# A change to a kernel

A Trainium2 kernel in Tile. Each change is traced through the code before it is run; then its result is given, and at the end why.

## The inputs

From the reference program:

~~~python
D_MODEL = 1024
BATCH = 1
SEQ = 1024
DEPTH = 1
GRID_W = 64
NA_HEAD_DIM = 64
NA_WIDTH = D_MODEL // 2
NA_HEADS = NA_WIDTH // NA_HEAD_DIM
NA_KH = 8
NA_KW = 16
GLA_HEADS = 4
GLA_VAL_WIDTH = D_MODEL - NA_WIDTH
GLA_DV = GLA_VAL_WIDTH // GLA_HEADS
GLA_DK = GLA_DV // 2
GLA_KEY_WIDTH = GLA_HEADS * GLA_DK
GLA_GATE_RANK = 16
GLA_GATE_NORM = 16.0
GLA_CHUNK = 64
D_MIX = NA_WIDTH + GLA_VAL_WIDTH
D_FF = 4 * D_MODEL
IN_SPLITS = [NA_WIDTH, NA_WIDTH, NA_WIDTH,
             GLA_KEY_WIDTH, GLA_KEY_WIDTH, GLA_VAL_WIDTH, GLA_VAL_WIDTH,
             GLA_GATE_RANK, GLA_GATE_RANK]
D_IN = sum(IN_SPLITS)
EPS = 1e-6
kernel_name = "hybrid_natten_gla_encoder_block"
_drawn_inputs = setup_inputs
def setup_inputs(seed: int = 0) -> dict:
    key = jax.random.key(seed)
    ks = jax.random.split(key, 16)
    nrm = lambda k, shape, s: jax.random.normal(k, shape, jnp.float32) * s
    L = DEPTH
    return {
        "x": nrm(ks[0], (BATCH, SEQ, D_MODEL), 1.0),
        "ln_mix_g": 1.0 + nrm(ks[1], (L, D_MODEL), 0.02),
        "w_in": nrm(ks[2], (L, D_MODEL, D_IN), D_MODEL ** -0.5),
        "na_rpb": nrm(ks[3], (L, NA_HEADS, 2 * NA_KH - 1, 2 * NA_KW - 1), 0.02),
        "gla_gate_up_fwd": nrm(ks[4], (L, GLA_GATE_RANK, GLA_KEY_WIDTH), GLA_GATE_RANK ** -0.5),
        "gla_gate_bias_fwd": nrm(ks[5], (L, GLA_KEY_WIDTH), 0.1),
        "gla_gate_up_bwd": nrm(ks[6], (L, GLA_GATE_RANK, GLA_KEY_WIDTH), GLA_GATE_RANK ** -0.5),
        "gla_gate_bias_bwd": nrm(ks[7], (L, GLA_KEY_WIDTH), 0.1),
        "gla_norm_g": 1.0 + nrm(ks[8], (L, GLA_DV), 0.02),
        "w_out": nrm(ks[9], (L, D_MIX, D_MODEL), D_MIX ** -0.5),
        "ln_ff_g": 1.0 + nrm(ks[10], (L, D_MODEL), 0.02),
        "w_ff1": nrm(ks[11], (L, D_MODEL, D_FF), D_MODEL ** -0.5),
        "w_ff2": nrm(ks[12], (L, D_FF, D_MODEL), D_FF ** -0.5),
        "ln_final_g": 1.0 + nrm(ks[13], (D_MODEL,), 0.02),
    }
def setup_inputs(seed=0):
    import zlib
    import numpy as np
    out = dict(_drawn_inputs(seed))
    spreads = {}
    factors = {'ln_mix_g': 2.951,
     'na_rpb': 41.136,
     'gla_gate_bias_fwd': 4.035,
     'gla_gate_bias_bwd': 4.263,
     'gla_norm_g': 6.445,
     'ln_ff_g': 10.278,
     'ln_final_g': 7.498}
    for name, (base, spread) in spreads.items():
        noise = np.random.default_rng([zlib.crc32(name.encode()), seed]).standard_normal(out[name].shape)
        drawn = base * np.exp(spread * noise) if base else spread * noise
        out[name] = __import__('jax').numpy.asarray(drawn.astype(out[name].dtype))
    for name, factor in factors.items():
        out[name] = (out[name] * factor).astype(out[name].dtype)
    return out
~~~

## The kernel

This version passes the check below. Lines that stand in the diff are not repeated here, as marked.

~~~python
from contextlib import ExitStack
import numpy as np
import concourse.bass as bass
import concourse.tile as tile
from concourse import mybir
from concourse._compat import with_exitstack
from concourse.masks import make_identity
F32 = mybir.dt.float32
F32R = mybir.dt.float32r
U32 = mybir.dt.uint32
AF = mybir.ActivationFunctionType
ALU = mybir.AluOpType
PSUM = bass.MemoryType.PSUM
DRAM = bass.MemoryType.DRAM
P = 128
D = 1024
T = 1024
H = 512
NK = D // P
ROWS, COLS = 16, 64
NB = 8
CW = 8
NH = 8
GH = 4
CH = 64
NCH = T // CH
FF = 4096
FCH = 4
EPS = 1e-6
LNSH = 2.0 ** -44
NEG = -1.0e36
@with_exitstack
def block_kernel(ctx, tc, xT, g_mix, w_in, w_z, rpb, na_mask, gu, gb, g_gla, sel_f, sel_b,
                 rst, w_out, g_ff, w1, w2, g_fin, out):
    nc = tc.nc
    V, S, PE, DMA, G = nc.vector, nc.scalar, nc.tensor, nc.sync, nc.gpsimd
    L = "left"
    R = "right"
    pool = lambda name, side, bufs=1: tc.tile_pool(name=name, bufs=bufs, side=side)
    ps = ctx.enter_context(tc.tile_pool(name="ps", bufs=2, space=PSUM))
    dr = ctx.enter_context(tc.tile_pool(name="dr", bufs=1, space=DRAM))
    cst = ctx.enter_context(pool("cst", L))
    stg = ctx.enter_context(pool("stg", L, 2))
    def bank(tag, name):
        return ps.tile([P, H], F32, tag=tag, name=name)
    ident = cst.tile([P, P], F32, tag="ident", name="ident")
    make_identity(nc, ident)
    ones = cst.tile([P, P], F32, tag="ones", name="ones")
    V.memset(ones, 1.0)
    gmix = cst.tile([P, NK], F32, tag="gmix", name="gmix")
    gff = cst.tile([P, NK], F32, tag="gff", name="gff")
# ... lines 52 to 88 stand in the diff
    yg_pool = ctx.enter_context(ExitStack())
    yg_p = yg_pool.enter_context(pool("yg", L))
    yg = [yg_p.tile([P, T], F32, tag=f"yg{h}", name=f"yg{h}") for h in range(GH)]
    n_stack = ExitStack()
# ... lines 93 to 179 stand in the diff
                S.copy(vt[:, hf * 4:(hf + 1) * 4, :], tb.rearrange("p (a b) -> p a b", a=4))
            proj(4 + h, ev)
        def gla_r(h):
# ... lines 183 to 236 stand in the diff
            for hf in range(2):
                cb = [bank("s", f"c{h}_{hf}_{i}") for i in range(2)]
                for i in range(8):
                    n = hf * 8 + i
                    o = 64 * (n % 2)
                    PE.matmul(cb[n % 2][:, (i // 2) * P:(i // 2 + 1) * P],
                              kt[o:o + 64, n // 2, :], vtok[h][o:o + 64, n // 2, :],
                              start=True, stop=True)
                for par in range(2):
                    src = cb[par].rearrange("p (a b) -> p a b", a=4)
                    n0 = hf * 8 + par
                    k = 4 if n0 + 7 < NCH else 3
                    S.copy(st[0:64, n0 + 1:n0 + 2 * k:2, :], src[0:64, 0:k, :])
                    k = 0 if n0 > 0 else 1
                    S.copy(st[64:128, n0 - 1 + 2 * k:n0 + 6:2, :], src[64:128, k:4, :])
            for i in range(1, NCH - 1):
                V.scalar_tensor_tensor(st[0:64, i + 1, :], st[0:64, i, :], dec[0:64, i:i + 1],
                                       st[0:64, i + 1, :], op0=ALU.mult, op1=ALU.add)
                j = NCH - 1 - i
                V.scalar_tensor_tensor(st[64:128, j - 1, :], st[64:128, j, :], dec[64:128, j:j + 1],
                                       st[64:128, j - 1, :], op0=ALU.mult, op1=ALU.add)
            for hf in range(2):
                ob = bank("o", f"o{h}_{hf}")
                a = [bank("s", f"a{h}_{hf}_{i}") for i in range(2)]
                for i in range(4):
                    j = hf * 4 + i
                    for dr_ in range(2):
                        o = 64 * dr_
# ... lines 265 to 272 stand in the diff
                              start=i == 0, stop=False, skip_group_check=True)
                for i in range(8):
                    n = hf * 8 + i
                    PE.matmul(ob[:, i * CH:(i + 1) * CH], st[:, n, :], qD[:, n * CH:(n + 1) * CH],
                              start=False, stop=i == 7, skip_group_check=True)
                c = slice(hf * H, (hf + 1) * H)
                sq = gp.tile([P, H], F32, tag="g0", name="osq", bufs=2)
# ... lines 280 to 319 stand in the diff
                V.scalar_tensor_tensor(bt[:, i, :], bt[:, i, :], 8.0, msk, op0=ALU.mult, op1=ALU.add)
            return bt
        for p in range(NH // 2):
            def perm(t, hf):
                return t.rearrange("p (b r c) -> p b r c", b=NB, r=ROWS)[:, :, hf * 8:(hf + 1) * 8, :]
            def nat(d):
                return d.rearrange("p (r b c) -> p b r c", r=8, b=NB)
            parts = []
            for nm, blk in (("q", 12 + p), ("k", 16 + p)):
# ... lines 329 to 342 stand in the diff
                    j = 4 * g + i
                    PE.transpose(tb[:, i * P:(i + 1) * P], vT[:, j * P:(j + 1) * P], ident)
                src = tb.rearrange("p (a h d) -> p a h d", a=4, h=2)
                hi = vhl[:, 4 * g:4 * g + 4, :, 0:64]
                S.copy(hi, src)
                V.tensor_tensor(vhl[:, 4 * g:4 * g + 4, :, 64:128], src, hi.bitcast(F32), op=ALU.subtract)
            bt = bias_for(p)
            pt = [[ap.tile([P, 3, 3, P], F32R, tag=f"pt{i}{j}", name=f"pt{p}{i}{j}") for j in range(2)]
                  for i in range(2)]
            ob = {}
            def pv(i, kt):
                q0, q1 = max(kt - 1, 0), min(kt + 1, NB - 1)
                for part in range(2):
                    for bk in range(q0 // 4, q1 // 4 + 1):
                        a, b = max(q0, 4 * bk), min(q1, 4 * bk + 3)
                        new = (i, bk) not in ob
                        if new:
                            ob[i, bk] = bank("o", f"no{p}_{i}_{bk}")
                        PE.matmul(ob[i, bk][:, (a % 4) * P:(b % 4 + 1) * P],
                                  vhl[:, kt, i, :],
                                  pt[i][part][:, kt % 3, a - kt + 1:b - kt + 2, :],
                                  start=new, stop=part == 1 and kt == min(4 * bk + 4, NB - 1),
                                  skip_group_check=True)
            def evac_o(i, bk):
                o = ob[i, bk]
                tmp = ap.tile([64, H], F32, tag="otmp", name="otmp")
                S.copy(tmp, o[64:128, :])
                dst = yn[p][i * 64:(i + 1) * 64, :].rearrange("p (r b c) -> p b r c", r=ROWS, b=NB)
                pr = lambda t: t.rearrange("p (b r c) -> p b r c", b=4, r=ROWS)
                V.tensor_tensor(dst[:, 4 * bk:4 * bk + 4], pr(o[0:64, :]), pr(tmp), op=ALU.add)
            for b in range(NB):
                k0, k1 = max(b - 1, 0), min(b + 1, NB - 1)
                nk = k1 - k0 + 1
                n = nk * P
                boff = 384 if b == 0 else 640 if b == NB - 1 else 0
                sc = [bank("s", f"sc{p}_{b}_{i}") for i in range(2)]
                for j, (a, k) in enumerate(((qh, kh), (qh, kl), (ql, kh))):
                    for i in range(2):
                        o = slice(i * 64, (i + 1) * 64)
                        PE.matmul(sc[i][:, :n], a[o, b * P:(b + 1) * P], k[o, k0 * P:(k1 + 1) * P],
                                  start=j == 0, stop=j == 2)
                sm = ap.tile([P, 2, 3], F32, tag="sm", name="sm", bufs=4)
                for i in range(2):
                    x = ap.tile([P, 384], F32, tag="x", name="xsc", bufs=4)
                    V.tensor_tensor_reduce(x[:, :n], sc[i][:, :n], bt[:, i, boff:boff + n], -0.125, 3.0e38,
                                           op0=ALU.add, op1=ALU.min, accum_out=sm[:, i, 0:1])
                    S.activation(x[:, :n], x[:, :n], AF.Exp, scale=-1.0, bias=sm[:, i, 0:1],
                                 accum_out=sm[:, i, 1:2])
                    V.reciprocal(sm[:, i, 2:3], sm[:, i, 1:2])
                    V.tensor_scalar(x[:, :n], x[:, :n], sm[:, i, 2:3], None, op0=ALU.mult)
                    tb = bank("t", f"pt{p}_{b}_{i}")
                    for j in range(nk):
                        PE.transpose(tb[:, j * P:(j + 1) * P], x[:, j * P:(j + 1) * P], ident)
                    runs = []
                    for j in range(nk):
                        kt = k0 + j
                        off = (kt % 3) * 3 + b - kt + 1
                        if runs and runs[-1][1] + 2 == off:
                            runs[-1][1] = off
                            runs[-1][3] += 1
                        else:
                            runs.append([off, off, j, 1])
                    flat = [t.rearrange("p a b c -> p (a b) c") for t in pt[i]]
                    for o0, o1, j, m in runs:
                        src = tb[:, j * P:(j + m) * P].rearrange("p (a b) -> p a b", a=m)
                        hi = flat[0][:, o0:o1 + 1:2, :]
                        S.copy(hi, src)
                        V.tensor_tensor(flat[1][:, o0:o1 + 1:2, :], src, hi.bitcast(F32), op=ALU.subtract)
                    done = [b - 1] if b < NB - 1 else [b - 1, b]
                    for kt in done:
                        if kt >= 0:
                            pv(i, kt)
                            if kt == 4:
# ... lines 416 to 458 stand in the diff
        us = {}
        def ff1(c):
            for j in range(FCH):
                wh, wl = weights(w1[c * FCH + j])
                uh = up.tile([P, T], F32R, tag="uh", name="uh", bufs=2 * FCH)
                ul = up.tile([P, T], F32R, tag="ul", name="ul", bufs=2 * FCH)
                us[c, j] = (uh, ul)
# ... lines 466 to 513 stand in the diff
    col = lambda g: np.ascontiguousarray(np.asarray(g).reshape(NK, P).T)
    def blocks(w):
        n = w.shape[1] // P
        return np.ascontiguousarray(
            w.reshape(NK, P, n, P).transpose(2, 1, 0, 3).reshape(n, P, D))
    w = np.asarray(w_in)[0]
    order = np.concatenate([np.arange(1536, 3072), np.arange(0, 1536)])
# ... lines 521 to 528 stand in the diff
                         np.asarray(gla_gate_bias_bwd)[0].reshape(GH, 64).T], axis=0)
    qr, qc = np.divmod(np.arange(P), CW)
    r0 = np.clip(qr - 4, 0, ROWS - 8)
    kr, kc = np.divmod(np.arange(P), CW)
    rowok = (kr[None] >= r0[:, None]) & (kr[None] < r0[:, None] + 8)
    msk = np.zeros((P, 7, P), bool)
    for s, (dl, lo, hi) in enumerate([(0, qc, qc + 16), (1, qc, qc + 16), (2, qc, qc + 16),
                                      (1, 8 + 0 * qc, 24 + 0 * qc), (2, 8 + 0 * qc, 24 + 0 * qc),
                                      (0, 0 * qc, 16 + 0 * qc), (1, 0 * qc, 16 + 0 * qc)]):
        j = 8 * dl + kc[None]
        msk[:, s] = rowok & (j >= lo[:, None]) & (j < hi[:, None])
    tok = np.arange(P)
# ... lines 541 to 547 stand in the diff
    return dict(
        xT=np.ascontiguousarray(np.asarray(x)[0].T.reshape(NK, P, T).transpose(1, 0, 2)),
        g_mix=col(ln_mix_g),
        w_in=blocks(w[:, order]),
# ... lines 552 to 561 stand in the diff
        w2=np.ascontiguousarray(w2b.reshape(nchunk * NK // 2, P, D)),
        g_fin=col(ln_final_g),
    )
_ORDER = ["xT", "g_mix", "w_in", "w_z", "rpb", "na_mask", "gu", "gb", "g_gla", "sel_f", "sel_b",
          "rst", "w_out", "g_ff", "w1", "w2", "g_fin"]
def kernel(**inputs):
    import concourse.bacc as _bacc
    from concourse.bass_utils import run_bass_kernel_spmd as _run
    host = _layout(**inputs)
    nc = _bacc.Bacc("TRN2", target_bir_lowering=False, num_devices=1)
    arrays, args = {}, []
    for name in _ORDER:
        a = host[name]
        arrays[f"in_{name}"] = a
        args.append(nc.dram_tensor(f"in_{name}", a.shape, mybir.dt.from_np(a.dtype),
                                   kind="ExternalInput").ap())
    args.append(nc.dram_tensor("out_0", (P, NK, T), F32, kind="ExternalOutput").ap())
    with tile.TileContext(nc) as tc:
        block_kernel(tc, *args)
    r = _run(nc, [arrays], core_ids=[0])
    got = r.results[0]["out_0"]
    return np.ascontiguousarray(got.transpose(2, 1, 0).reshape(1, T, D))
~~~

## The check

Each version is built for the chip and then run in the instruction-level simulator with its race detector on. The run must end, and the outputs must be finite and agree with the reference within bounds. A version can fail by a data race, a semaphore race, a deadlock, NaN or inf, wrong values, a read of memory that it has not written, or a refusal by the build. The simulator fills memory that was never written with NaN and refuses most reads of bytes that still belong to an earlier tile. Tile gives a tile its slot at its first write; tiles of one tag take their slots in the order in which the code first writes them, while other ready work may be reordered; a deadlock over slots is found when the kernel is built. The race detector takes semaphore waits and drains, with what follows from them, as order. Queue order serves between TensorE's matmuls and transposes, except in the row-tile case below; on another engine it does not order a compute instruction's write after an earlier compute instruction's read, whatever the distance. It also counts as data races, when nothing orders them, two engines on one PSUM bank and 32-partition quadrant, reads included; two matmuls from different row tiles of one tiling mode into one bank and quadrant; and two Pool instructions in which different Q7 cores both read or both write the same 16 partitions, the cores being counted from each operand's start partition. A wait on an engine's compute instruction covers its earlier compute instructions. Most reads of SBUF or PSUM bytes last written under another tensor's name are refused, padding included.

## Change 1, to the kernel above

~~~diff
--- before.py
+++ after.py
@@ -52,37 +52,45 @@
     gfin = cst.tile([P, NK], F32, tag="gfin", name="gfin")
     ggla = cst.tile([P, 1], F32, tag="ggla", name="ggla")
     gbs = cst.tile([P, GH], F32, tag="gbs", name="gbs")
-    for t, a in ((gmix, g_mix), (gff, g_ff), (gfin, g_fin), (ggla, g_gla), (gbs, gb)):
+    S.dma_start(gmix, g_mix)
+    for t, a in ((gff, g_ff), (gfin, g_fin), (ggla, g_gla), (gbs, gb)):
         G.dma_start(t, a)
+    gbn = cst.tile([P, GH], F32, tag="gbn", name="gbn")
+    G.tensor_scalar(gbn, gbs, -1.0, None, op0=ALU.mult)
     epsb = cst.tile([P, 1], F32, tag="epsb", name="epsb")
     V.memset(epsb, EPS * LNSH)
+    epsn = cst.tile([P, 1], F32, tag="epsn", name="epsn")
+    V.memset(epsn, -0.5 * EPS)
     expb = cst.tile([P, 1], F32, tag="expb", name="expb")
     V.memset(expb, float(0.5 * np.log(LNSH)))
     S.preload_act_table_set("natural_log_exp_and_others")
-    def weights(block, tag=""):
+    def weights(block):
         wf = stg.tile([P, D], F32, tag="wf", name="wf")
         DMA.dma_start(wf, block)
+        return split(wf)
+    def split(wf):
         wh = stg.tile([P, D], F32R, tag="wh", name="wh", bufs=3)
         wl = stg.tile([P, D], F32R, tag="wl", name="wl", bufs=3)
         S.copy(wh, wf)
         V.tensor_tensor(wl, wf, wh.bitcast(F32), op=ALU.subtract)
         return wh, wl
-    def product(dst, wh, wl, xh, xl, n=NK, first=True, last=True, woff=0):
-        for k in range(n):
+    def product(dst, wh, wl, xh, xl, ks=range(NK), woff=0):
+        for k in ks:
             a = wh[:, woff + k * P: woff + (k + 1) * P]
             b = wl[:, woff + k * P: woff + (k + 1) * P]
             h, l = xh(k), xl(k)
-            PE.matmul(dst, a, h, start=first and k == 0, stop=False)
+            PE.matmul(dst, a, h, start=k == ks[0], stop=False)
             PE.matmul(dst, a, l, start=False, stop=False)
-            PE.matmul(dst, b, h, start=False, stop=last and k == n - 1)
-    def rstd_from(v, scale, wk, tag, n, tmp=None, bufs=1):
-        y = wk.tile([P, n], F32, tag=tag + "y", name=tag + "y")
+            PE.matmul(dst, b, h, start=False, stop=k == ks[-1])
+    def rstd_from(v, scale, wk, tag, n, tmp=None, bufs=1, y=None):
+        if y is None:
+            y = wk.tile([P, n], F32, tag=tag + "y", name=tag + "y")
         t = wk.tile([P, n], F32, tag=tmp or tag + "t", name=tag + "t", bufs=bufs)
         S.activation(t, v, AF.Ln, bias=epsb[:, 0:1], scale=scale * LNSH)
         S.activation(y, t, AF.Exp, bias=expb[:, 0:1], scale=-0.5)
         u = wk.tile([P, n], F32, tag=tmp or tag + "u", name=tag + "u", bufs=bufs)
-        V.tensor_scalar(u, v, -0.5 * scale, -0.5 * EPS, op0=ALU.mult, op1=ALU.add)
-        V.tensor_tensor(t, y, y, op=ALU.mult)
+        S.activation(u, v, AF.Identity, bias=epsn[:, 0:1], scale=-0.5 * scale)
+        S.activation(t, y, AF.Square)
         V.tensor_tensor(t, t, u, op=ALU.mult)
         V.scalar_tensor_tensor(y, t, 1.5, y, op0=ALU.add, op1=ALU.mult)
         return y
@@ -93,87 +101,131 @@
     n_p = n_stack.enter_context(pool("nT", R))
     nh = n_p.tile([P, NK, T], F32R, tag="nh", name="nh")
     nl = n_p.tile([P, NK, T], F32R, tag="nl", name="nl")
+    rms = n_p.tile([P, T], F32, tag="rms", name="rms")
+    def proj_mm(d, wh, wl, c0, n, first):
+        c = slice(c0, c0 + n)
+        product(d[:, c0 % H:c0 % H + n], wh, wl, lambda k: nh[:, k, c], lambda k: nl[:, k, c])
+    def proj(blk, evac, w=None, tag="mm", step=H):
+        wh, wl = w or weights(w_in[blk])
+        for hf in range(2):
+            d = bank(tag, f"proj{blk}_{hf}")
+            for c0 in range(hf * H, (hf + 1) * H, step):
+                proj_mm(d, wh, wl, c0, step, c0 == hf * H)
+            evac(hf, d)
+    gla_stack = ExitStack()
+    g0 = gla_stack.enter_context(pool("gla0", R))
+    zT = g0.tile([P, T], F32R, tag="zT", name="zT")
+    guh = g0.tile([P, GH * P], F32R, tag="guh", name="guh")
+    gul = g0.tile([P, GH * P], F32R, tag="gul", name="gul")
+    rsts = g0.tile([P, H], F32, tag="rsts", name="rsts")
+    wf0 = []
     Q = 256
-    with pool("x", R, 2) as xp:
-        for q in range(T // Q):
+    with pool("x", R) as xp:
+        xq = []
+        wzf = xp.tile([P, NK, 32], F32, tag="wzf", name="wzf")
+        wz = xp.tile([P, NK, P], F32R, tag="wz", name="wz")
+        V.memset(wz.bitcast(U32), 0)
+        guf = xp.tile([P, GH * P], F32, tag="guf", name="guf")
+        def load_x(q):
+            xs = xp.tile([P, NK, Q], F32, tag="xs", name="xs", bufs=4)
+            for k in range(0, NK, 4):
+                DMA.dma_start(xs[:, k:k + 4, :], xT[:, k:k + 4, q * Q:(q + 1) * Q])
+            xq.append(xs)
+        def load_w(blk):
+            wf = stg.tile([P, D], F32, tag="wf", name="wf")
+            DMA.dma_start(wf, w_in[blk])
+            wf0.append(wf)
+        def do_x(q):
             sl = slice(q * Q, (q + 1) * Q)
-            xs = xp.tile([P, NK, Q], F32, tag="xs", name="xs")
+            xs = xq[q]
+            for k in range(NK):
+                S.activation(nh[:, k, sl], xs[:, k, :], AF.Copy, scale=gmix[:, k:k + 1])
+                V.scalar_tensor_tensor(nl[:, k, sl], xs[:, k, :], gmix[:, k:k + 1],
+                                       nh[:, k, sl].bitcast(F32), op0=ALU.mult, op1=ALU.subtract)
+        def do_norm(q):
+            sl = slice(q * Q, (q + 1) * Q)
+            sq = xq[q]
             for k in range(0, NK, 4):
-                DMA.dma_start(xs[:, k:k + 4, :], xT[:, k:k + 4, sl])
-            sq = xp.tile([P, NK, Q], F32, tag="sq", name="sq")
-            for k in range(0, NK, 4):
-                S.activation(sq[:, k:k + 4, :], xs[:, k:k + 4, :], AF.Square)
+                S.activation(sq[:, k:k + 4, :], sq[:, k:k + 4, :], AF.Square)
             V.tensor_tensor(sq[:, 0:4, :], sq[:, 0:4, :], sq[:, 4:8, :], op=ALU.add)
             V.tensor_tensor(sq[:, 0:2, :], sq[:, 0:2, :], sq[:, 2:4, :], op=ALU.add)
             V.tensor_tensor(sq[:, 0, :], sq[:, 0, :], sq[:, 1, :], op=ALU.add)
-            v = bank("o", "ssq")
+            v = bank("t", "ssq")
             PE.matmul(v[:, :Q], ones, sq[:, 0, :], start=True, stop=True)
-            r = rstd_from(v[:, :Q], 1.0 / D, xp, "n", Q)
-            for k in range(NK):
-                V.scalar_tensor_tensor(xs[:, k, :], xs[:, k, :], gmix[:, k:k + 1], r,
-                                       op0=ALU.mult, op1=ALU.mult)
-            for k in range(0, NK, 4):
-                S.copy(nh[:, k:k + 4, sl], xs[:, k:k + 4, :])
-                V.tensor_tensor(nl[:, k:k + 4, sl], xs[:, k:k + 4, :],
-                                nh[:, k:k + 4, sl].bitcast(F32), op=ALU.subtract)
-    def proj(blk, evac):
-        wh, wl = weights(w_in[blk])
+            rstd_from(v[:, :Q], 1.0 / D, xp, "n", Q, y=rms[:, sl])
+        DMA.dma_start(wzf, w_z)
+        load_x(0)
+        load_w(0)
+        load_x(1)
+        load_w(2)
+        load_x(2)
+        load_x(3)
+        S.copy(wz[:, :, 0:32], wzf)
+        V.tensor_tensor(wz[:, :, 32:64], wzf, wz[:, :, 0:32].bitcast(F32), op=ALU.subtract)
+        do_x(0)
+        w_q0 = split(wf0[0])
+        do_x(1)
+        w_k0 = split(wf0[1])
+        do_x(2)
+        do_x(3)
+        for q in range(4):
+            do_norm(q)
+        G.dma_start(guf, gu)
+        G.dma_start(rsts, rst)
+        S.copy(guh, guf)
+        V.tensor_tensor(gul, guf, guh.bitcast(F32), op=ALU.subtract)
         for hf in range(2):
             c = slice(hf * H, (hf + 1) * H)
-            d = bank("mm", f"proj{blk}_{hf}")
-            product(d, wh, wl, lambda k: nh[:, k, c], lambda k: nl[:, k, c])
-            evac(hf, d)
+            d = bank("mm", f"z{hf}")
+            for c0 in range(hf * H, (hf + 1) * H, Q):
+                o = d[:, c0 % H:c0 % H + Q]
+                for k in range(NK):
+                    PE.matmul(o, wz[:, k, :], nh[:, k, c0:c0 + Q], start=k == 0, stop=False)
+                    PE.matmul(o, wz[:, k, :], nl[:, k, c0:c0 + Q], start=False, stop=k == NK - 1)
+            zf = xp.tile([64, H], F32, tag="zf", name="zf")
+            V.tensor_tensor(zf, d[0:64, :], rms[0:64, c], op=ALU.mult)
+            S.copy(zT[0:64, c], zf)
+            V.tensor_tensor(zT[64:128, c], zf, zT[0:64, c].bitcast(F32), op=ALU.subtract)
     with pool("gla", R) as gp:
-        zT = gp.tile([64, T], F32, tag="zT", name="zT")
-        gus = gp.tile([64, GH * P], F32, tag="gus", name="gus")
-        G.dma_start(gus, gu)
-        rsts = gp.tile([P, H], F32, tag="rsts", name="rsts")
-        G.dma_start(rsts, rst)
-        selF = gp.tile([P, 4, P], F32, tag="selF", name="selF")
-        selB = gp.tile([P, 4, P], F32, tag="selB", name="selB")
+        selF = gp.tile([P, 1, P], F32, tag="selF", name="selF")
+        selB = gp.tile([P, 1, P], F32, tag="selB", name="selB")
         G.dma_start(selF, sel_f)
         G.dma_start(selB, sel_b)
         asb = [gp.tile([P, 4, P], F32, tag=f"asb{i}", name=f"asb{i}") for i in range(2)]
         for a in asb:
             G.memset(a, 0.0)
-        wzf = gp.tile([P, NK, 32], F32, tag="wzf", name="wzf")
-        DMA.dma_start(wzf, w_z)
-        wz = gp.tile([P, NK, P], F32R, tag="wz", name="wz")
-        V.memset(wz.bitcast(U32), 0)
-        S.copy(wz[:, :, 0:32], wzf)
-        V.tensor_tensor(wz[:, :, 32:64], wzf, wz[:, :, 0:32].bitcast(F32), op=ALU.subtract)
-        for hf in range(2):
-            c = slice(hf * H, (hf + 1) * H)
-            d = bank("mm", f"z{hf}")
-            for k in range(NK):
-                PE.matmul(d, wz[:, k, :], nh[:, k, c], start=k == 0, stop=False)
-                PE.matmul(d, wz[:, k, :], nl[:, k, c], start=False, stop=k == NK - 1)
-            S.copy(zT[:, c], d[0:64, :])
+        rpb1 = dr.tile([CW, NH, 3, 31, CW], F32, tag="rpb1", name="rpb1")
+        rpb2 = dr.tile([P, NH, 3, P], F32, tag="rpb2", name="rpb2")
+        for c in range(CW):
+            for dl in range(3):
+                o = 8 * dl + 7 - c
+                G.dma_start(rpb1[c, :, dl, :, :], rpb[:, :, o:o + CW])
+        for r in range(ROWS):
+            G.dma_start(rpb2[r * CW:(r + 1) * CW].rearrange("c h d a -> c (h d) a"),
+                        rpb1[:, :, :, 15 - r:31 - r, :].rearrange("c h d a b -> c (h d) (a b)"))
         qd, kd = {}, {}
-        def gla_qk(g):
-            for (dic, blk, sc) in ((qd, g, 0.125), (kd, 2 + g, 1.0)):
+        def gla_qk(g, wq=None, wk=None, **kw):
+            for (dic, blk, sc, w) in ((qd, g, 0.125, wq), (kd, 2 + g, 1.0, wk)):
+                t = "q" if dic is qd else "k"
                 for i in range(2):
-                    t = "q" if dic is qd else "k"
-                    dic[2 * g + i] = gp.tile([P, T], F32, tag=f"{t}d{i}", name=f"{t}d{2*g+i}")
+                    dic[2 * g + i] = g0.tile([P, T], F32, tag=f"{t}d{i}", name=f"{t}d{2*g+i}")
                 def ev(hf, d, dic=dic, sc=sc):
                     c = slice(hf * H, (hf + 1) * H)
                     for i in range(2):
                         dst = dic[2 * g + i]
-                        src = d[i * 64:(i + 1) * 64, :]
-                        if sc != 1.0:
-                            S.mul(dst[0:64, c], src, sc)
-                            S.mul(dst[64:128, c], src, sc)
-                        else:
-                            V.tensor_copy(dst[0:64, c], src)
-                            V.tensor_copy(dst[64:128, c], src)
-                proj(blk, ev)
+                        a, b = (slice(0, 64), slice(64, 128))[::1 - 2 * i]
+                        V.scalar_tensor_tensor(dst[a, c], d[a, :], sc, rms[a, c],
+                                               op0=ALU.mult, op1=ALU.mult)
+                        S.copy(dst[b, c], dst[a, c])
+                proj(blk, ev, w, tag="so"[dic is kd] if wq else "mm", **kw)
         vtok = {}
+        gated, normed = set(), set()
         def gla_v(h):
             vt = gp.tile([P, NCH // 2, P], F32, tag="vtok", name=f"vtok{h}", bufs=2)
             vtok[h] = vt
             def ev(hf, d):
-                tmp = gp.tile([P, H], F32, tag="vtmp", name="vtmp", bufs=2)
-                S.copy(tmp, d)
+                tmp = gp.tile([P, H], F32, tag="g1", name="vtmp", bufs=2)
+                V.tensor_tensor(tmp, d, rms[:, hf * H:(hf + 1) * H], op=ALU.mult)
                 tb = bank("t", f"vt{h}_{hf}")
                 for i in range(4):
                     PE.transpose(tb[:, i * P:(i + 1) * P], tmp[:, i * P:(i + 1) * P], ident)
@@ -183,54 +235,65 @@
             def ev(hf, d):
                 c = slice(hf * H, (hf + 1) * H)
                 t = gp.tile([P, H], F32, tag="g0", name="rt", bufs=2)
-                S.activation(t, d, AF.Abs)
+                m = gp.tile([P, H], F32, tag="g1", name="rm", bufs=2)
+                V.tensor_tensor(m, d, rms[:, c], op=ALU.mult)
+                S.activation(t, m, AF.Abs)
                 S.activation(t, t, AF.Exp, scale=-1.0)
                 S.activation(t, t, AF.Ln, bias=1.0)
-                V.scalar_tensor_tensor(t, d, 0.0, t, op0=ALU.min, op1=ALU.subtract)
+                V.scalar_tensor_tensor(t, m, 0.0, t, op0=ALU.min, op1=ALU.subtract)
                 S.activation(t, t, AF.Exp)
-                V.scalar_tensor_tensor(yg[h][:, c], d, ggla[:, 0:1], t, op0=ALU.mult, op1=ALU.mult)
+                dst = t if h in normed else yg[h][:, c]
+                V.scalar_tensor_tensor(dst, m, ggla[:, 0:1], t, op0=ALU.mult, op1=ALU.mult)
+                if h in normed:
+                    V.tensor_tensor(yg[h][:, c], yg[h][:, c], t, op=ALU.mult)
             proj(8 + h, ev)
-        def gla_head(h):
+            gated.add(h)
+        keep = {}
+        def gla_gates(h):
             b = gp.tile([P, T], F32, tag="b", name=f"b{h}")
             for hf in range(2):
                 c = slice(hf * H, (hf + 1) * H)
                 d = bank("s", f"la{h}_{hf}")
-                PE.matmul(d, gus[:, h * P:(h + 1) * P], zT[:, c], start=True, stop=True)
+                PE.matmul(d, guh[:, h * P:(h + 1) * P], zT[:, c], start=True, stop=False)
+                PE.matmul(d, gul[:, h * P:(h + 1) * P], zT[:, c], start=False, stop=True)
                 t = gp.tile([P, H], F32, tag="g0", name="lt", bufs=2)
+                m = gp.tile([P, H], F32, tag="g1", name="lm", bufs=2)
                 S.activation(t, d, AF.Abs, bias=gbs[:, h:h + 1])
+                S.activation(m, d, AF.Relu, bias=gbn[:, h:h + 1], scale=-1.0)
                 S.activation(t, t, AF.Exp, scale=-1.0)
                 S.activation(t, t, AF.Ln, bias=1.0)
-                m = gp.tile([P, H], F32, tag="g1", name="lm", bufs=2)
-                V.tensor_scalar(m, d, gbs[:, h:h + 1], 0.0, op0=ALU.add, op1=ALU.min)
-                V.tensor_tensor(m, m, t, op=ALU.subtract)
+                V.tensor_tensor(m, m, t, op=ALU.add)
                 V.tensor_tensor_scan(b[0:64, c], rsts[0:64, :], m[0:64, :], 0.0,
                                      op0=ALU.mult, op1=ALU.add)
                 V.tensor_tensor_scan(b[64:128, c][:, ::-1], rsts[64:128, ::-1], m[64:128, ::-1],
                                      0.0, op0=ALU.mult, op1=ALU.add)
             b3 = b.rearrange("p (n c) -> p n c", c=CH)
-            qD = gp.tile([P, T], F32, tag="qD", name=f"qD{h}")
-            kI = gp.tile([P, T], F32, tag="kI", name=f"kI{h}")
             kD = gp.tile([P, T], F32, tag="kD", name=f"kD{h}")
-            dec = gp.tile([P, NCH], F32, tag="dec", name=f"dec{h}")
-            kD3 = kD.rearrange("p (n c) -> p n c", c=CH)
+            dec = gp.tile([P, NCH], F32, tag="dec", name=f"dec{h}", bufs=2)
+            bl = gp.tile([P, NCH], F32, tag="bl", name=f"bl{h}")
             for (lo, hi, e) in ((0, 64, CH - 1), (64, 128, 0)):
-                last = b3[lo:hi, :, e:e + 1]
-                S.activation(dec[lo:hi, :], last.rearrange("p n c -> p (n c)"), AF.Exp, scale=1.0 / 16)
-                V.tensor_tensor(kD3[lo:hi], last.to_broadcast([64, NCH, CH]), b3[lo:hi],
-                                op=ALU.subtract)
-            S.activation(kD, kD, AF.Exp, scale=1.0 / 16)
+                S.mul(bl[lo:hi, :], b3[lo:hi, :, e], -1.0 / 16)
+            S.activation(dec, bl, AF.Exp)
+            for n in range(NCH):
+                c = slice(n * CH, (n + 1) * CH)
+                S.activation(kD[:, c], b[:, c], AF.Exp, scale=1.0 / 16, bias=bl[:, n:n + 1])
             V.tensor_tensor(kD, kD, kd[h], op=ALU.mult)
-            S.activation(qD, b, AF.Exp, scale=1.0 / 16)
-            V.tensor_tensor(qD, qD, qd[h], op=ALU.mult)
-            S.activation(kI, b, AF.Exp, scale=-1.0 / 16)
-            V.tensor_tensor(kI, kI, kd[h], op=ALU.mult)
-            kt = gp.tile([P, NCH // 2, P], F32, tag="kt", name=f"kt{h}")
+            kt = gp.tile([P, NCH // 2, P], F32, tag="kt", name=f"kt{h}", bufs=2)
             for hf in range(2):
                 tb = bank("t", f"kt{h}_{hf}")
                 for i in range(4):
                     j = hf * 4 + i
                     PE.transpose(tb[:, i * P:(i + 1) * P], kD[:, j * P:(j + 1) * P], ident)
                 S.copy(kt[:, hf * 4:(hf + 1) * 4, :], tb.rearrange("p (a b) -> p a b", a=4))
+            qD = gp.tile([P, T], F32, tag="qD", name=f"qD{h}", bufs=2)
+            kI = gp.tile([P, T], F32, tag="kI", name=f"kI{h}", bufs=2)
+            S.activation(qD, b, AF.Exp, scale=-1.0 / 16)
+            V.tensor_tensor(qD, qD, qd[h], op=ALU.mult)
+            S.activation(kI, b, AF.Exp, scale=1.0 / 16)
+            V.tensor_tensor(kI, kI, kd[h], op=ALU.mult)
+            keep[h] = (dec, kt, qD, kI)
+        def gla_out(h):
+            dec, kt, qD, kI = keep[h]
             st = gp.tile([P, NCH, P], F32, tag="st", name=f"st{h}")
             G.memset(st[0:64, 0, :], 0.0)
             G.memset(st[64:128, NCH - 1, :], 0.0)
@@ -265,8 +328,9 @@
                         PE.matmul(a[dr_][:, i * P:(i + 1) * P], kI[o:o + 64, j * P:(j + 1) * P],
                                   qD[o:o + 64, j * P:(j + 1) * P], start=True, stop=True)
                 ab = asb[hf]
-                V.copy_predicated(ab, selF.bitcast(U32), a[0].rearrange("p (a b) -> p a b", a=4))
-                V.copy_predicated(ab, selB.bitcast(U32), a[1].rearrange("p (a b) -> p a b", a=4))
+                for sel, src in ((selF, a[0]), (selB, a[1])):
+                    V.copy_predicated(ab, sel.bitcast(U32).to_broadcast([P, 4, P]),
+                                      src.rearrange("p (a b) -> p a b", a=4))
                 for i in range(4):
                     j = hf * 4 + i
                     PE.matmul(ob[:, i * P:(i + 1) * P], vtok[h][:, j, :], ab[:, i, :],
@@ -280,40 +344,39 @@
                 S.activation(sq, ob, AF.Square)
                 v = bank("t", f"ov{h}_{hf}")
                 PE.matmul(v, ones, sq, start=True, stop=True)
-                r = rstd_from(v, 1.0 / P, gp, "n", H)
-                V.tensor_tensor(yg[h][:, c], yg[h][:, c], r, op=ALU.mult)
-                V.tensor_tensor(yg[h][:, c], yg[h][:, c], ob, op=ALU.mult)
-        gla_qk(0)
+                r = rstd_from(v, 1.0 / P, gp, "n", H, "g1", 2)
+                if h in gated:
+                    V.tensor_tensor(r, yg[h][:, c], r, op=ALU.mult)
+                V.tensor_tensor(yg[h][:, c], r, ob, op=ALU.mult)
+            normed.add(h)
+        gla_qk(0, w_q0, w_k0, step=Q)
         gla_v(0)
+        gla_gates(0)
+        gla_v(1)
         gla_r(0)
-        gla_head(0)
-        gla_v(1)
+        gla_gates(1)
         gla_r(1)
-        gla_head(1)
+        gla_out(0)
         gla_qk(1)
         gla_v(2)
+        gla_out(1)
+        gla_gates(2)
         gla_r(2)
-        gla_head(2)
         gla_v(3)
+        gla_gates(3)
+        gla_out(2)
         gla_r(3)
-        gla_head(3)
+        gla_out(3)
+    gla_stack.close()
     yn_p = yg_pool.enter_context(pool("yn", L))
     yn = [yn_p.tile([P, T], F32, tag=f"yn{h}", name=f"yn{h}") for h in range(NH // 2)]
-    with pool("na", R) as ap:
+    with pool("na", L) as ap:
         msk = ap.tile([P, 896], F32, tag="msk", name="msk")
         G.dma_start(msk, na_mask)
-        r1 = dr.tile([CW, NH, 3, 31, CW], F32, tag="r1", name="r1")
-        for c in range(CW):
-            for dl in range(3):
-                o = 8 * dl + 7 - c
-                G.dma_start(r1[c, :, dl, :, :], rpb[:, :, o:o + CW])
         def bias_for(p):
             bt = ap.tile([P, 2, 896], F32, tag="bt", name=f"bt{p}")
-            for r in range(ROWS):
-                rows = slice(r * CW, (r + 1) * CW)
-                for i in range(2):
-                    src = r1[:, 2 * p + i, :, 15 - r:31 - r, :].rearrange("c d a b -> c d (a b)")
-                    DMA.dma_start(bt[rows, i, 0:384].rearrange("c (d a) -> c d a", d=3), src)
+            DMA.dma_start(bt[:, :, 0:384].rearrange("p h (d a) -> p h d a", d=3),
+                          rpb2[:, 2 * p:2 * p + 2, :, :])
             V.tensor_copy(bt[:, :, 384:640], bt[:, :, 128:384])
             V.tensor_copy(bt[:, :, 640:896], bt[:, :, 0:256])
             for i in range(2):
@@ -329,14 +392,19 @@
                 th = ap.tile([P, T], F32R, tag=nm + "h", name=f"{nm}h{p}")
                 tl = ap.tile([P, T], F32R, tag=nm + "l", name=f"{nm}l{p}")
                 def ev(hf, d, th=th, tl=tl):
-                    S.copy(perm(th, hf), nat(d))
-                    V.tensor_tensor(perm(tl, hf), nat(d), perm(th, hf).bitcast(F32), op=ALU.subtract)
+                    t = ap.tile([P, H], F32, tag="qt", name="qt", bufs=2)
+                    V.tensor_tensor(t, d, rms[:, hf * H:(hf + 1) * H], op=ALU.mult)
+                    S.copy(perm(th, hf), nat(t))
+                    V.tensor_tensor(perm(tl, hf), nat(t), perm(th, hf).bitcast(F32), op=ALU.subtract)
                 proj(blk, ev)
                 parts += [th, tl]
             qh, ql, kh, kl = parts
             vT = ap.tile([P, T], F32, tag="vT", name=f"vT{p}")
             vhl = ap.tile([P, NB, 2, P], F32R, tag="vhl", name=f"vhl{p}")
-            proj(20 + p, lambda hf, d: S.copy(perm(vT, hf), nat(d)))
+            proj(20 + p, lambda hf, d: V.tensor_tensor(
+                perm(vT, hf), nat(d), nat(rms[:, hf * H:(hf + 1) * H]), op=ALU.mult))
+            if p == NH // 2 - 1:
+                n_stack.close()
             for g in range(2):
                 tb = bank("t", f"nvt{p}_{g}")
                 for i in range(4):
@@ -416,43 +484,50 @@
                                 evac_o(i, 0)
                             if kt == NB - 1:
                                 evac_o(i, 1)
-    n_stack.close()
-    h_p = ctx.enter_context(pool("h", R))
-    hT = h_p.tile([P, NK, T], F32, tag="hT", name="hT")
-    n2_p = ctx.enter_context(pool("n2", R))
-    n2h = [n2_p.tile([P, NK, H], F32R, tag=f"n2h{i}", name=f"n2h{i}") for i in range(2)]
-    n2l = [n2_p.tile([P, NK, H], F32R, tag=f"n2l{i}", name=f"n2l{i}") for i in range(2)]
-    with pool("yhl", L) as yp:
-        y = yn + yg
-        for hf in range(2):
-            c = slice(hf * H, (hf + 1) * H)
-            yh = yp.tile([P, NK, H], F32R, tag="yh", name=f"yh{hf}")
-            yl = yp.tile([P, NK, H], F32R, tag="yl", name=f"yl{hf}")
-            for k in (4, 5, 6, 7, 0, 1, 2, 3):
-                S.copy(yh[:, k, :], y[k][:, c])
-                V.tensor_tensor(yl[:, k, :], y[k][:, c], yh[:, k, :].bitcast(F32), op=ALU.subtract)
-            acc = yp.tile([P, H], F32, tag="acc", name=f"acc{hf}")
-            for d in range(NK):
-                xt = yp.tile([P, H], F32, tag="xt", name="xt", bufs=2)
-                DMA.dma_start(xt, xT[:, d, c])
-                wh, wl = weights(w_out[d])
-                o = bank("mm", f"op{hf}_{d}")
-                product(o, wh, wl, lambda k: yh[:, k, :], lambda k: yl[:, k, :])
-                V.tensor_tensor(hT[:, d, c], o, xt, op=ALU.add)
-                if d == 0:
-                    S.activation(acc, hT[:, d, c], AF.Square)
-                else:
-                    sq = yp.tile([P, H], F32, tag="sq", name="sq2", bufs=3)
-                    S.activation(sq, hT[:, d, c], AF.Square)
-                    V.tensor_tensor(acc, acc, sq, op=ALU.add)
-            v = bank("t", f"v2_{hf}")
-            PE.matmul(v, ones, acc, start=True, stop=True)
-            r = rstd_from(v, 1.0 / D, yp, "rs", H, "sq", 3)
-            for k in range(NK):
-                t = yp.tile([P, H], F32, tag="sq", name="n2t", bufs=3)
-                V.scalar_tensor_tensor(t, hT[:, k, c], gff[:, k:k + 1], r, op0=ALU.mult, op1=ALU.mult)
-                S.copy(n2h[hf][:, k, :], t)
-                V.tensor_tensor(n2l[hf][:, k, :], t, n2h[hf][:, k, :].bitcast(F32), op=ALU.subtract)
+    hT = ctx.enter_context(pool("h", R)).tile([P, NK, T], F32, tag="hT", name="hT")
+    a1 = ctx.enter_context(pool("a1", R, 2))
+    a2 = ctx.enter_context(pool("a2", R, 2))
+    a3 = yg_pool.enter_context(pool("a3", L, 2))
+    half = lambda pl, name: pl.tile([P, NK, H], F32R, tag="half", name=name)
+    yp = yg_pool.enter_context(pool("op", L))
+    y = yn + yg
+    n2 = []
+    yhl = []
+    for hf in range(2):
+        c = slice(hf * H, (hf + 1) * H)
+        pl = (a1, a3)[hf]
+        yh, yl = half(pl, f"yh{hf}"), half(pl, f"yl{hf}")
+        yhl.append((yh, yl))
+        DMA.dma_start(hT[:, :, c], xT[:, :, c])
+        for k in (4, 5, 6, 7, 0, 1, 2, 3):
+            S.copy(yh[:, k, :], y[k][:, c])
+            V.tensor_tensor(yl[:, k, :], y[k][:, c], yh[:, k, :].bitcast(F32), op=ALU.subtract)
+    for hf in range(2):
+        c = slice(hf * H, (hf + 1) * H)
+        yh, yl = yhl[hf]
+        acc = yp.tile([P, H], F32, tag="acc", name=f"acc{hf}")
+        for d in range(NK):
+            wh, wl = weights(w_out[d])
+            o = bank("mm", f"op{hf}_{d}")
+            product(o, wh, wl, lambda k: yh[:, k, :], lambda k: yl[:, k, :], ks=(4, 5, 6, 7, 0, 1, 2, 3))
+            V.tensor_tensor(hT[:, d, c], hT[:, d, c], o, op=ALU.add)
+            if d == 0:
+                S.activation(acc, hT[:, d, c], AF.Square)
+            else:
+                sq = yp.tile([P, H], F32, tag="sq", name="sq2", bufs=3)
+                S.activation(sq, hT[:, d, c], AF.Square)
+                V.tensor_tensor(acc, acc, sq, op=ALU.add)
+        v = bank("t", f"v2_{hf}")
+        PE.matmul(v, ones, acc, start=True, stop=True)
+        r = rstd_from(v, 1.0 / D, yp, "rs", H, "sq", 3)
+        pl = (a2, a1)[hf]
+        n2h, n2l = half(pl, f"n2h{hf}"), half(pl, f"n2l{hf}")
+        n2.append((n2h, n2l))
+        for k in range(NK):
+            t = yp.tile([P, H], F32, tag="sq", name="n2t", bufs=3)
+            V.scalar_tensor_tensor(t, hT[:, k, c], gff[:, k:k + 1], r, op0=ALU.mult, op1=ALU.mult)
+            S.copy(n2h[:, k, :], t)
+            V.tensor_tensor(n2l[:, k, :], t, n2h[:, k, :].bitcast(F32), op=ALU.subtract)
     yg_pool.close()
     with pool("u", L) as up:
         nchunk = FF // P // FCH
@@ -466,48 +541,61 @@
                 for hf in range(2):
                     s = slice(hf * H, (hf + 1) * H)
                     d = bank("mm" if j % 2 else "s", f"u{c}_{j}_{hf}")
-                    product(d, wh, wl, lambda k: n2h[hf][:, k, :], lambda k: n2l[hf][:, k, :])
+                    product(d, wh, wl, lambda k: n2[hf][0][:, k, :], lambda k: n2[hf][1][:, k, :])
                     u = up.tile([P, H], F32, tag="u", name="u", bufs=2)
                     V.tensor_scalar(u, d, 0.0, None, op0=ALU.max)
                     V.tensor_tensor(u, u, u, op=ALU.mult)
                     S.copy(uh[:, s], u)
                     V.tensor_tensor(ul[:, s], u, uh[:, s].bitcast(F32), op=ALU.subtract)
-        def ff2_part(c, hf, d, wh, wl):
-            s = slice(hf * H, (hf + 1) * H)
-            o = bank("o" if d % 2 else "t", f"f2_{c}_{d}_{hf}")
-            product(o, wh, wl, lambda k: us[c, k][0][:, s], lambda k: us[c, k][1][:, s],
-                    n=FCH, woff=(d % 2) * FCH * P)
-            V.tensor_tensor(hT[:, d, s], hT[:, d, s], o, op=ALU.add)
+        def ff2_part(c, s, d, wh, wl):
+            n = s.stop - s.start
+            o = bank("o" if d % 2 else "t", f"f2_{c}_{d}_{s.start}")
+            product(o[:, :n], wh, wl, lambda k: us[c, k][0][:, s], lambda k: us[c, k][1][:, s],
+                    ks=range(FCH), woff=(d % 2) * FCH * P)
+            V.tensor_tensor(hT[:, d, s], hT[:, d, s], o[:, :n], op=ALU.add)
         def ff2(c):
             for dp in range(NK // 2):
                 wh, wl = weights(w2[c * (NK // 2) + dp])
                 for d in (2 * dp, 2 * dp + 1):
                     for hf in range(2):
-                        ff2_part(c, hf, d, wh, wl)
+                        ff2_part(c, slice(hf * H, (hf + 1) * H), d, wh, wl)
         ff1(0)
         for c in range(1, nchunk):
             ff1(c)
             ff2(c - 1)
-        for hf in range(2):
-            c = slice(hf * H, (hf + 1) * H)
-            acc = up.tile([P, H], F32, tag="acc", name=f"facc{hf}")
+        wlast = []
+        for dp in range(NK // 2):
+            wf = stg.tile([P, D], F32, tag="wf", name="wf")
+            DMA.dma_start(wf, w2[(nchunk - 1) * (NK // 2) + dp])
+            wh = up.tile([P, T], F32R, tag="uh", name="uh", bufs=2 * FCH)
+            wl = up.tile([P, T], F32R, tag="ul", name="ul", bufs=2 * FCH)
+            S.copy(wh, wf)
+            V.tensor_tensor(wl, wf, wh.bitcast(F32), op=ALU.subtract)
+            wlast.append((wh, wl))
+        for c0, n in ((0, H), (H, Q), (H + Q, Q)):
+            c = slice(c0, c0 + n)
+            acc = up.tile([P, n], F32, tag="acc", name=f"facc{c0}")
+            v = bank("mm", f"vf_{c0}")
             for dp in range(NK // 2):
-                wh, wl = weights(w2[(nchunk - 1) * (NK // 2) + dp])
+                wh, wl = wlast[dp]
                 for d in (2 * dp, 2 * dp + 1):
-                    ff2_part(nchunk - 1, hf, d, wh, wl)
+                    ff2_part(nchunk - 1, c, d, wh, wl)
                     if d == 0:
                         S.activation(acc, hT[:, d, c], AF.Square)
                     else:
-                        sq = up.tile([P, H], F32, tag="sq", name="fsq", bufs=3)
+                        sq = up.tile([P, n], F32, tag="sq", name="fsq", bufs=3)
                         S.activation(sq, hT[:, d, c], AF.Square)
-                        V.tensor_tensor(acc, acc, sq, op=ALU.add)
-            v = bank("mm", f"vf_{hf}")
-            PE.matmul(v, ones, acc, start=True, stop=True)
-            r = rstd_from(v, 1.0 / D, up, "f", H, "sq", 3)
-            for k in range(NK):
-                V.scalar_tensor_tensor(hT[:, k, c], hT[:, k, c], gfin[:, k:k + 1], r,
-                                       op0=ALU.mult, op1=ALU.mult)
-                DMA.dma_start(out[:, k, c], hT[:, k, c])
+                        if d < NK - 1:
+                            V.tensor_tensor(acc, acc, sq, op=ALU.add)
+                    S.activation(hT[:, d, c], hT[:, d, c], AF.Copy, scale=gfin[:, d:d + 1])
+            PE.matmul(v[:, :n], ones, acc, start=True, stop=False)
+            PE.matmul(v[:, :n], ones, sq, start=False, stop=True)
+            r = rstd_from(v[:, :n], 1.0 / D, up, "f", n, "sq", 3)
+            m = D // n
+            for k in range(0, NK, m):
+                V.tensor_tensor(hT[:, k:k + m, c], hT[:, k:k + m, c],
+                                r.unsqueeze(1).to_broadcast([P, m, n]), op=ALU.mult)
+                DMA.dma_start(out[:, k:k + m, c], hT[:, k:k + m, c])
 def _layout(x, ln_mix_g, w_in, na_rpb, gla_gate_up_fwd, gla_gate_bias_fwd, gla_gate_up_bwd,
             gla_gate_bias_bwd, gla_norm_g, w_out, ln_ff_g, w_ff1, w_ff2, ln_final_g):
     f = np.float32
@@ -521,8 +609,8 @@
     w2 = np.asarray(w_ff2)[0]
     nchunk = FF // P // FCH
     w2b = w2.reshape(nchunk, FCH, P, NK // 2, 2, P).transpose(0, 3, 2, 4, 1, 5)
-    gu = np.zeros((64, GH, P), f)
-    for o in (0, 32):
+    gu = np.zeros((P, GH, P), f)
+    for o in (0, 32, 64, 96):
         gu[o:o + 16, :, 0:64] = np.asarray(gla_gate_up_fwd)[0].reshape(16, GH, 64)
         gu[o + 16:o + 32, :, 64:128] = np.asarray(gla_gate_up_bwd)[0].reshape(16, GH, 64)
     gb = np.concatenate([np.asarray(gla_gate_bias_fwd)[0].reshape(GH, 64).T,
@@ -541,7 +629,6 @@
     same = (tok[:, None] // CH) == (tok[None] // CH)
     selF = same & (tok[:, None] <= tok[None])
     selB = same & (tok[:, None] > tok[None])
-    rep = lambda m: np.ascontiguousarray(np.broadcast_to(m[:, None, :], (P, 4, P)).astype(f))
     rst = np.ones((P, H), f)
     rst[0:64, 0::CH] = 0.0
     rst[64:128, CH - 1::CH] = 0.0
@@ -552,10 +639,10 @@
         w_z=np.ascontiguousarray(w[:, 3072:3104].reshape(NK, P, 32).transpose(1, 0, 2)),
         rpb=np.ascontiguousarray(np.pad(np.asarray(na_rpb)[0], ((0, 0), (8, 8), (0, 0)))),
         na_mask=np.where(msk, f(0), f(NEG)).reshape(P, 896).astype(f),
-        gu=gu.reshape(64, GH * P),
+        gu=gu.reshape(P, GH * P),
         gb=np.ascontiguousarray(gb),
         g_gla=np.ascontiguousarray(np.asarray(gla_norm_g)[0].reshape(P, 1)),
-        sel_f=rep(selF), sel_b=rep(selB), rst=rst,
+        sel_f=selF.astype(f).reshape(P, 1, P), sel_b=selB.astype(f).reshape(P, 1, P), rst=rst,
         w_out=blocks(np.asarray(w_out)[0]),
         g_ff=col(ln_ff_g),
         w1=blocks(np.asarray(w_ff1)[0]),
~~~

### Trace

1. Hunks, in order.
 - Constants: gmix moves to the ACT queue; `gbn` and `epsn` are new; `weights` splits in two; `product` takes `ks`; `rstd_from` takes `y`.
 - Front end: `rms` [P,T] joins the nT pool; a `gla0` pool appears; x loads into four `xs` slots; normalisation moves behind the projections; z goes into `zT` at 128 rows.
 - GLA: `sel` shrinks to [P,1,P]; `rpb1`/`rpb2` live in DRAM; head is split into `gla_gates` and `gla_out`; signs of `b` flip; tags g0/g1 are shared.
 - NA: pool moves to the left side; `qt` is new; `n_stack` closes inside the pair loop.
 - Output: `a1`, `a2`, `a3` halves; `hT` is preloaded with x.
 - FF end: last weights sit in `uh`/`ul` slots; columns 512, 256, 256; gfin is applied early.
 - Host: `gu` at 128 rows, sel unreplicated.

2. Does deferring the norm keep the values? `nh` is `AF.Copy` of x times gmix, and `nl` is x*gmix minus nh, so the projections lack only the token factor. `PE.matmul(v[:, :Q], ones, sq[:, 0, :]...)` puts the token sum in every partition, so `rms` may multiply any feature row. q, k, v, r, z and the NA evacuations each multiply by `rms` once. `Square` in place on xs follows both reads of xs in `do_x`, a dependency that Tile records. All four quarters of `rms` are written before the first reader, `V.tensor_tensor(zf, ...)`.

3. Rsqrt: u is `AF.Identity` with bias epsn = -0.5*EPS and scale -0.5*scale, as before; t is y squared; y*(1.5+t*u) is unchanged. The Trainium skill's ScalarE page lists copy, identity, abs and relu as members of every table set.

4. Two start groups in one bank. In `proj` with step=Q, columns 0:256 run k=0..7, then columns 256:512 start again. Does the second start destroy the first? The Trainium skill's PSUM page says `first_mm` clears bits over the bank but not data; the first group is complete by then. Both groups are TensorE writes to one tile, and quarter 0 of nh precedes quarter 1. The z bank is the same. The data survive.

5. z path: d rows 0:32 and 32:64 are from the high and low parts of w_z. zT 0:64 takes the high part of zf, 64:128 the rest. `for o in (0, 32, 64, 96)` supplies the gate weights for each of the four groups. `guh` plus `gul` times zT is then the full product. The V write at partition 64 reads two inputs, both starting at 0, so no quadrant mismatch arises.

6. Preloaded weights. wf slots: block 0, then block 2; `w_q0` and `w_k0` are the splits. `gla_qk(0)` uses blk 0 for q and 2+0 for k. They match. wh/wl slots: two of three held; the third serves `gla_v(0)`, and wf slots are free after the splits. No cycle.

7. `gla_qk` evacuation: i=0 gives a=0:64, b=64:128; i=1 reverses the pair. dst[a] comes from the same partitions of d and rms; `S.copy(dst[b, c], dst[a, c])` fills the other half. Both halves are written as before.

8. Gate signs. m = relu(-d-gb) + ln(1+e^-|d+gb|), which is minus the old value; so b is minus the old b. bl = -b_last/16 equals old last/16, taken at e=63 for 0:64 and e=0 for 64:128. dec = exp(bl); kD = exp(b/16+bl) is the old exp((last-b)/16); qD uses -1/16, kI +1/16. All agree. Chunks n=0, 7, 15 use columns 0:64, 448:512, 960:1024 with their own bl column.

9. Slot order in GLA. vtok, kt, qD, kI and dec have two slots. `gla_v(2)` follows `gla_out(0)`; `gla_gates(2)` and `gla_v(3)` follow `gla_out(1)`; `gla_gates(3)` follows too. qd/kd have one slot: `gla_qk(1)` follows gates(0) and gates(1), the last readers. In `rstd_from` t and u both take g1, two slots, with earlier vtmp/rm/lm tiles already consumed in program order. ny has one slot and is read out per half. No deadlock is found.

10. `gated`: every `gla_r(h)` precedes `gla_out(h)`, so yg is written before r*yg is formed, and then r*ob goes to yg with one PSUM input. The lines deciding the order are the eight calls of r and out. Correct.

11. Space in GLA. Left: constants about 1312, stg 32768, yg 16384: 50464. nT: 65536+4096=69632. gla0: 4096+3*2048+16384=26624. gla: sel 1024, asb 4096, vtok 8192, g0 and g1 8192, b and kD 8192, dec and bl 192, kt, qD, kI, st 32768, ny 2048: 64704. Sum 211424 against about 208 KiB. It fits by about 1,400 bytes. During the x phase xs is 32 KiB plus about 11 KiB, less than gla.

12. Space in NA: left 50464+16384 (yn) plus msk 3584, bt 7168, q/k 16384, qt 4096, vT 4096, vhl 8192, pt 18432, otmp 2048, sm 128, x 6144, giving 137120; right 69632. Sum 206752. Fits.

13. Space at the output: right h 32768, a1 32768, a2 32768 = 98304. Left 66848 + a3 32768 + acc, sq, rsy 10240 = 109856. Sum 208160, about 4,700 below the limit.

14. Is closing `n_stack` at the last pair safe? The projections of p=3, including the vT evacuation reading `rms`, are issued before it; later lines of the pair touch only na tiles. na stands on the left, so right-side closing order holds.

15. rpb: o reaches 23, and 23+8=31 is the padded width. rpb2 row r*8+c takes rpb1[c, h, d, 15-r:31-r], as the old bt fill did. (h d) strides 744 and 248 merge, (a b) merges. The DRAM tiles are tracked, so the read in `bias_for` waits.

16. Predicated copy: the mask is broadcast with step 0 over four blocks, the same triangle repeated, equal to the old replication; only one operand is PSUM.

17. Halves: yh0/yl0 in a1, yh1/yl1 in a3, n2 of half 0 in a2, n2 of half 1 in a1 after half 0's projections consumed yh0. `ks=(4,...,3)` starts at 4 and stops at 3. hT starts as x, then adds o. Right.

18. FF end: chunks 6 and 7 fill eight uh slots; after `ff2(6)` four come free for the four wlast pairs, while chunk 7 stays live. Last sq is summed by a second matmul with start=False. Square reads hT before the gfin scale overwrites it, a recorded dependency. m=2 for 512 and 4 for 256, r broadcast over m; the k trips cover all eight blocks. r is [P,n], so shapes agree.

19. Pool: gbn is a [P,4] SBUF operation starting at partition 0, after its DMA. The st memsets keep their partitions and cores from head to head.

20. Forecast: no fault was found. The riskiest change is the GLA footprint, closed by the 211424-byte sum, and next the early `n_stack.close()`, closed by the vT projection being issued above it. Remaining doubt rests on builder acceptance of the new broadcasts. A pass is expected.

Verdict before the run: it passes the check (chance of passing: 82 in 100).

### Result

The version passed the check.

## Why change 1 passed

A near version deadlocked:

~~~text
DeadlockException: Deadlock detected!
Tile st1_923 (needed by I-924, InstMemset from kernel.py::289) is waiting for a slot of tag 'st' of pool 'gla' (bufs=1); all of that tag's slots are held by st0_752.
Tile c1_1_0_940 (needed by I-942, InstMatmult from kernel.py::296) is waiting for a slot of tag 's' of pool 'ps' (bufs=2); all of that tag's slots are held by c1_0_0_926, c1_0_1_927.
Tile proj8_0_1864 (needed by I-1865, InstMatmult from kernel.py::82) is waiting for a slot of tag 'mm' of pool 'ps' (bufs=2); all of that tag's slots are held by proj7_0_1482, proj7_1_1515.
[cut]
~~~

From that version to this one:

~~~diff
--- before.py
+++ after.py
@@ -279,5 +279,5 @@
                 S.activation(kD[:, c], b[:, c], AF.Exp, scale=1.0 / 16, bias=bl[:, n:n + 1])
             V.tensor_tensor(kD, kD, kd[h], op=ALU.mult)
-            kt = gp.tile([P, NCH // 2, P], F32, tag="kt", name=f"kt{h}")
+            kt = gp.tile([P, NCH // 2, P], F32, tag="kt", name=f"kt{h}", bufs=2)
             for hf in range(2):
                 tb = bank("t", f"kt{h}_{hf}")
@@ -286,4 +286,13 @@
                     PE.transpose(tb[:, i * P:(i + 1) * P], kD[:, j * P:(j + 1) * P], ident)
                 S.copy(kt[:, hf * 4:(hf + 1) * 4, :], tb.rearrange("p (a b) -> p a b", a=4))
+            qD = gp.tile([P, T], F32, tag="qD", name=f"qD{h}", bufs=2)
+            kI = gp.tile([P, T], F32, tag="kI", name=f"kI{h}", bufs=2)
+            S.activation(qD, b, AF.Exp, scale=-1.0 / 16)
+            V.tensor_tensor(qD, qD, qd[h], op=ALU.mult)
+            S.activation(kI, b, AF.Exp, scale=1.0 / 16)
+            V.tensor_tensor(kI, kI, kd[h], op=ALU.mult)
+            keep[h] = (dec, kt, qD, kI)
+        def gla_out(h):
+            dec, kt, qD, kI = keep[h]
             st = gp.tile([P, NCH, P], F32, tag="st", name=f"st{h}")
             G.memset(st[0:64, 0, :], 0.0)
@@ -304,13 +313,4 @@
                     k = 0 if n0 > 0 else 1
                     S.copy(st[64:128, n0 - 1 + 2 * k:n0 + 6:2, :], src[64:128, k:4, :])
-            qD = gp.tile([P, T], F32, tag="qD", name=f"qD{h}", bufs=2)
-            kI = gp.tile([P, T], F32, tag="kI", name=f"kI{h}", bufs=2)
-            S.activation(qD, b, AF.Exp, scale=-1.0 / 16)
-            V.tensor_tensor(qD, qD, qd[h], op=ALU.mult)
-            S.activation(kI, b, AF.Exp, scale=1.0 / 16)
-            V.tensor_tensor(kI, kI, kd[h], op=ALU.mult)
-            keep[h] = (dec, st, qD, kI)
-        def gla_out(h):
-            dec, st, qD, kI = keep[h]
             for i in range(1, NCH - 1):
                 V.scalar_tensor_tensor(st[0:64, i + 1, :], st[0:64, i, :], dec[0:64, i:i + 1],
@@ -345,5 +345,5 @@
                 v = bank("t", f"ov{h}_{hf}")
                 PE.matmul(v, ones, sq, start=True, stop=True)
-                r = rstd_from(v, 1.0 / P, gp, "n", H)
+                r = rstd_from(v, 1.0 / P, gp, "n", H, "g1", 2)
                 if h in gated:
                     V.tensor_tensor(r, yg[h][:, c], r, op=ALU.mult)
@@ -354,18 +354,18 @@
         gla_gates(0)
         gla_v(1)
+        gla_r(0)
         gla_gates(1)
+        gla_r(1)
         gla_out(0)
         gla_qk(1)
         gla_v(2)
+        gla_out(1)
         gla_gates(2)
-        gla_out(1)
+        gla_r(2)
         gla_v(3)
         gla_gates(3)
         gla_out(2)
+        gla_r(3)
         gla_out(3)
-        gla_r(0)
-        gla_r(1)
-        gla_r(2)
-        gla_r(3)
     gla_stack.close()
     yn_p = yg_pool.enter_context(pool("yn", L))
~~~

The easiest place to break was the single-slot tag `st`. The call list runs `gla_gates(1)` before `gla_out(0)`, so a tile that lives from gates to out needs two slots where its last use in `gla_out(0)` stands behind work that waits for head 1's tile.

In the near version `gla_gates` wrote `st` (memsets, chunk products, copies) and kept it through `keep[h] = (dec, st, qD, kI)`. The message says `st1_923` waits while `st0_752` holds the only slot. `st0` ends its use in `gla_out(0)`, which also needs banks of tag `s` for `a`. Those come after head 1's `cb` banks in the written order. `c1_1_0_940` cannot start, because `c1_0_0_926` and `c1_0_1_927` hold both `s` slots; their copies go to the unplaced `st1`. That closes the cycle (likely in these links; the message names the waits and holders). The check gives the rule that tiles of one tag are first written in code order; a slot comes free only after all accesses of its tile.

Here `st` is allocated inside `gla_out`, and all of `st0`'s uses stand before `gla_out(1)` first writes `st1`. What crosses instead is `kt`, `qD`, `kI` and `dec`, each with `bufs=2`. The second `kt` slot adds 4096 bytes; sending t and u of `rstd_from` to `"g1"` saves 4096, so the sum stays 211424 of about 208 KiB.

On a chip. No chip run of this version is shown, and a pass in the simulator leaves that open.

The trace in hindsight. Step 9 decided it, by running the slot order of the tiles that cross from gates to out. It found no deadlock but never named `st` or the `s` banks, the tags where the near version stuck; step 11 only counted `st`'s bytes.

Step 14, "later lines of the pair touch only na tiles", is false: `evac_o` writes `yn[p]`, transposes read `ident`, and PSUM banks are used. None is an nT tile, so the early close holds.

Step 15, "31 is the padded width", is false: `o:o+CW` slices the last axis, 2 * 16 - 1 = 31, which is not padded; the padded axis is the middle one, 15 + 16.

The sums 211424, 206752 and 208160 recount correctly. The pass settles the doubt over the broadcasts at build and in simulation.

To carry over. When a routine is split so that a second head's first half runs before the first head's second half, list each tile carried across, and give it two slots or move its first write into the second half. Include the PSUM banks whose evacuation writes into such a tile.
